# A change to a kernel

A Trainium2 kernel in raw Bass. Each change is traced through the code before it is run; then its result is given, and at the end why.

## The inputs

From the reference program:

~~~python
D_MODEL = 1024
BATCH = 1
SEQ = 1024
DEPTH = 1
CHUNK = 64
Q_BLOCK = 128
EPS = 1e-6
DA_HEADS = 4
DA_HEAD_DIM = 64
DA_V_DIM = 2 * DA_HEAD_DIM
DA_WIDTH = DA_HEADS * DA_V_DIM
ALIBI_MAX = 8.0
RET_HEADS = 4
RET_QK_DIM = 64
RET_V_DIM = 128
RET_WIDTH = RET_HEADS * RET_V_DIM
MIX_WIDTH = DA_WIDTH + RET_WIDTH
DA_Q_COLS = DA_HEADS * 2 * DA_HEAD_DIM
DA_K_COLS = DA_HEADS * 2 * DA_HEAD_DIM
DA_V_COLS = DA_WIDTH
RET_Q_COLS = RET_HEADS * RET_QK_DIM
RET_K_COLS = RET_HEADS * RET_QK_DIM
RET_V_COLS = RET_WIDTH
RET_G_COLS = RET_WIDTH
IN_COLS = DA_Q_COLS + DA_K_COLS + DA_V_COLS + RET_Q_COLS + RET_K_COLS + RET_V_COLS + RET_G_COLS
MOE_GROUPS = 4
MOE_EXPERTS_PER_GROUP = 8
MOE_EXPERTS = MOE_GROUPS * MOE_EXPERTS_PER_GROUP
MOE_TOP_K = 2
MOE_HIDDEN = 512
MOE_BLOCK = 128
N_MIXERS = 4
D_FF = 4 * D_MODEL
RMS_EPS = 1e-6
CONV_KERNEL = 31
SHORT_CONV = 3
FOX_HEADS = 16
FOX_HEAD_DIM = D_MODEL // FOX_HEADS
GLA_HEADS = 4
GLA_DK = D_MODEL // 2
GLA_DV = D_MODEL
def setup_inputs(seed=0):
    out = dict(first_inputs(seed))
    for name, value in second_inputs(seed + 1).items():
        if name != "x":
            out[name + "_2"] = value
    return out
def setup_inputs(seed=0):
    import zlib
    import numpy as np
    out = dict(_drawn_inputs(seed))
    spreads = {}
    factors = {'da_lambda_q2': 8.0,
     'router_group_b': 4.538,
     'router_expert_b': 3.091,
     'a_b_in_2': 4.532,
     'a_ln_b_2': 5.151,
     'a_b_out_2': 3.086}
    for name, (base, spread) in spreads.items():
        noise = np.random.default_rng([zlib.crc32(name.encode()), seed]).standard_normal(out[name].shape)
        drawn = base * np.exp(spread * noise) if base else spread * noise
        out[name] = __import__('jax').numpy.asarray(drawn.astype(out[name].dtype))
    for name, factor in factors.items():
        out[name] = (out[name] * factor).astype(out[name].dtype)
    return out
~~~

## The kernel

This version passes the check below. Parts that the changes do not touch are left out, as marked.

~~~python
import math
from contextlib import ExitStack
import numpy as np
import concourse.bass as bass
from concourse import mybir
F32 = mybir.dt.float32
F16 = mybir.dt.float16
BF16 = mybir.dt.bfloat16
I32 = mybir.dt.int32
ALU = mybir.AluOpType
ACT = mybir.ActivationFunctionType
AX = mybir.AxisListType
P = 128
S = 1024
D = 1024
TT = S // P
KT = D // P
NH = 4
DH = 64
DV = 128
CHUNK = 64
EPS = 1e-6
NE = 32
NG = 4
EG = NE // NG
HID = 512
DFF = 4 * D
TAPS = 31
LAMBDA_INIT = 0.8 - 0.6 * math.exp(-0.3 * 0)
WS = 64.0
IWS = 1.0 / WS
UC = 512
UK = 4
SLOTS = 4
BLK_MAX = NE + 15
NOVER = BLK_MAX - NE
PH = 4
CG = P // PH
MC = S // PH
ND = 9
NCG = D // (P // PH)
WD = ND * P
DENSE_A = 16
def constants():
    p = np.arange(P)
    slopes = 2.0 ** (-8.0 * np.arange(1, NH + 1) / NH)
    lg = np.log1p(-(2.0 ** (-5.0 - np.arange(NH))))
    rel = p[None, :] - p[:, None]
    by_bank = [0, 2, 1, 3]
    dec = np.where(rel[:, None, :] >= 0, np.exp(lg[None, :, None] * np.maximum(rel, 0)[:, None, :]), 0.0) * DH ** -0.5
    dec = dec[:, by_bank]
    kdec = np.repeat(np.exp(lg[None, :] * (P - 1 - p)[:, None]) * DH ** -0.5, DH, axis=1)
    head_of = lambda t: 2 * t + (p // DH)
    qdec = np.stack([np.where((p // DH == h % 2)[:, None], np.exp(lg[h] * (p + 1.0))[None, :], 0.0)
                     for h in range(NH)], axis=1)
    cdec = np.stack([np.repeat(np.exp(lg[head_of(t)] * P)[:, None], DV, axis=1) for t in range(2)], axis=1)
# ... lines 57 to 63 stand in the diff
                     for s in slopes], axis=1)
    half = np.concatenate([np.eye(P), corr.reshape(P, -1), np.triu(np.ones((P, P)), 1), np.ones((P, P))],
                          axis=1).astype(np.float32)
    half = np.ascontiguousarray((half.view(np.uint32) >> 16).astype(np.uint16)).view(np.float32)
    pos_k = np.stack([np.arange(S) - (S - P), np.ones(S)])
    pos_q = np.stack([np.repeat(slopes, P), np.concatenate([-s * p for s in slopes])])
    pos = np.zeros((P, S + NH * P), np.float16)
    pos[0:2] = np.concatenate([pos_k, pos_q], axis=1)
    blk = (p[:, None] // (P // PH) == p[None, :] // (P // PH)).astype(np.float32)
    return {"c_blk": blk, "c_ret": ret.astype(np.float32), "c_misc": misc.astype(np.float32), "c_half": half, "c_pos": pos}
RET_COLS = NH * P + NH * DH + NH * P + 2 * DV
M_ID, M_IO, M_IOB = 0, P, 2 * P
M_REV = M_IOB + BLK_MAX + 1
M_TOK = M_REV + NE
M_EPS = M_TOK + TT
M_ONE = M_EPS + 1
MISC_COLS = M_ONE + P
class Chain:
    def __init__(self, engine, sem, base=0):
        self.engine, self.sem, self.n, self.base = engine, sem, 0, base
    def done(self, instruction):
        self.n += 1
        instruction.then_inc(self.sem, 1)
        self.engine.wait_ge(self.sem, self.base + self.n)
def build(nc, a, out):
    with ExitStack() as ctx:
        def sb(name, cols, dt=F32, rows=P):
            return ctx.enter_context(nc.sbuf_tensor(name, [rows, cols], dt))
        def sem(name):
            return ctx.enter_context(nc.semaphore(name))
        H = sb("resid", TT * D)[:, :].rearrange("p (t d) -> p t d", t=TT)
        XTF = sb("xt", 2 * KT * S // 2)
        XH = XTF[:, 0:4096].bitcast(F16).rearrange("p (k t) -> p k t", k=KT)
        XL = XTF[:, 4096:8192].bitcast(F16).rearrange("p (k t) -> p k t", k=KT)
        stage = sb("stage", SLOTS * UK * UC)
        split = sb("split", SLOTS * 2 * UK * UC, F16)
        AR = sb("arena", 12288)
        xnf = sb("xn", 2 * D)
        xn = xnf[:, :].rearrange("p (b d) -> p b d", b=2)
        junk = sb("junk", D)
        gb = sb("gb", D)
        misc = sb("misc", MISC_COLS)
        halfw = sb("half", 7 * P // 2)
        Z = sb("zone", 2304)
        cols = sb("cols", 512)
        ident = misc[:, M_ID:M_ID + P]
        eps = misc[:, M_EPS:M_EPS + 1]
        half = halfw[:, :].bitcast(BF16)
        identb = half[:, 0:P]
        corr = half[:, P:P + NH * P].rearrange("p (h k) -> p h k", h=NH)
        tri = half[:, 5 * P:6 * P]
        onesb = half[:, 6 * P:7 * P]
        ret = Z[:, 0:RET_COLS]
        decT = ret[:, 0:512].rearrange("p (b c) -> p b c", b=2)
        kdec = ret[:, 512:768]
        qdec = ret[:, 768:1280].rearrange("p (t j c) -> p t j c", t=2, j=2)
        cdec = ret[:, 1280:1536]
        pos = Z[:, RET_COLS:RET_COLS + (S + NH * P) // 2].bitcast(F16)
        pos_k = pos[:, 0:S]
        pos_q = pos[:, S:S + NH * P].rearrange("p (h q) -> p h q", h=NH)
        ss = cols[:, 0:8]
        std = cols[:, 8:16]
        rstd = cols[:, 16:24]
        ss4, std4, rst4 = cols[:, 24:28], cols[:, 28:32], cols[:, 32:36]
        lsum, lexp, neglam = cols[:, 36:38], cols[:, 38:40], cols[:, 40:41]
        c1 = cols[:, 41:42]
        negmax, rows_sum, rows_rec = cols[:, 64:128], cols[:, 128:192], cols[:, 192:256]
        ssA, stdA, rstA = cols[:, 256:288], cols[:, 288:320], cols[:, 320:352]
        subg = cols[:, 384:512]
        wk = cols[:, 64:80].rearrange("p (k t) -> p k t", k=2)
        tok_of = cols[:, 96:96 + BLK_MAX + 1].bitcast(I32)
        idx2 = cols[:, 144:146].bitcast(I32)
        idx = [cols[:, 144 + i:145 + i].bitcast(I32) for i in range(2)]
        dest_of = cols[:, 164:164 + BLK_MAX + 1].bitcast(I32)
        dst = [cols[:, 212 + i:213 + i].bitcast(I32) for i in range(2)]
        over_e = cols[0:1, 146:146 + NOVER + 1].bitcast(I32)
        n_over = cols[0:1, 162:163].bitcast(I32)
# ... lines 141 to 183 left out
        xn_rows = nc.dram_tensor("xn_rows", (S, D), F32, kind="Internal").ap()
        y_rows = nc.dram_tensor("y_rows", (2 * S, D), F32, kind="Internal").ap()
        x2_rows = nc.dram_tensor("x2_rows", (S, D), F32, kind="Internal").ap()
# ... lines 187 to 266 left out
        s_gx = [sem(f"x_gathered{i}") for i in range(2)]
# ... lines 268 to 276 left out
        s_sx = sem("store_index_column")
        s_rows = sem("gather_rows_cleared")
        s_gi = sem("first_gathers_issued")
# ... lines 280 to 287 left out
        s_ys = [sem(f"y_stored{i}") for i in range(2)]
# ... lines 289 to 398 left out
        def xt_hi(act, r, t):
            act.wait_ge(s_tr, TT * r + t + 1)
            dst = xh2(t) if r == 4 else XH[:, :, t * P:(t + 1) * P]
            nc.scalar.activation(dst, tpair(t % 2), ACT.Copy).then_inc(s_xh, 1)
# ... lines 403 to 414 left out
        def chunk_dest(c, ft, tk):
            tok = slice(tk * 512, tk * 512 + 512)
            return [lambda: (QR if ft < 2 else KR)[:, ft % 2, tok], lambda: VR[:, tk, :], lambda: SG[:, tk, :],
                    lambda: (QQ[0][:, ft, tok], ql(ft)[:, tok]), lambda: (KK[0][:, ft, tok], KL0[:, ft, tok]),
# ... lines 419 to 438 left out
        def expert_load(sp, kind, e):
            s0 = {"up": 0, "gate": 2, "down": 4}[kind]
            for i in range(2):
                s = s0 + i
                src = a["w_" + kind][bass.ds(2 * e + i, 1), :, :].rearrange("o p c -> (o p) c")
                if not (isinstance(e, int) and BASE[s] + e == 0):
# ... lines 445 to 447 left out
        def expert_hi(act, s, e):
            act.wait_ge(s_wl[s], 16 * (BASE[s] + 1) + 16 * e)
            if not (isinstance(e, int) and e == 0):
# ... lines 451 to 456 left out
        def expert_product(pe, bank, s0, e, lh, ll, done, between=None):
# ... lines 458 to 543 left out
        def mlp_hi(act, s, c):
            act.wait_ge(s_wl[s], 16 * (RM + 1) + 16 * c)
            if isinstance(c, int) and c == 0:
# ... lines 547 to 578 left out
            off[0] += n
            if len(shape) == 2:
                return v.rearrange("p (a b) -> p a b", a=shape[0])
            if len(shape) == 3:
                return v.rearrange("p (a b c) -> p a b c", a=shape[0], b=shape[1])
            return v
        BIG = 1e38
        rL = work(TT * 36, TT, 36)
        rG, rE = rL[:, :, 0:NG], rL[:, :, NG:NG + NE]
        rgm, rgx = work(TT), work(TT)
        rgo = work(TT * NG, TT, NG)
        rex = work(TT * NG, TT, NG)
        rEm = work(TT * NE, TT, NE)
        rtmp = work(TT * NE, TT, NE)
        roh = [work(TT * NE, TT, NE) for _ in range(2)]
        rm = [work(TT), work(TT)]
        rix = work(2 * TT, 2, TT)
        rde, rgs = work(TT), work(TT)
        rM = work(TT * NE // 2).bitcast(BF16).rearrange("p (t e) -> p t e", t=TT)
        rex_t = work(1)
        rcmp = work(NE)
        rexb = work(P // 2).bitcast(BF16)
        rthr = work(8)
        rrank, rbq, rst_ = work(2 * TT, 2, TT), work(2 * TT, 2, TT), work(2 * TT, 2, TT)
        rblk, rpos, rv = work(2 * TT, 2, TT), work(2 * TT, 2, TT), work(2 * TT, 2, TT)
        rc7 = work(2 * TT * 7, 2 * TT, 7)
        rinc = work(NE)
        rov = work((NOVER + 1) * NE, NOVER + 1, NE)
        rbe = work(NOVER + 1)
        row = work(2 * TT, 2, TT)
        rsec = work(BLK_MAX + 1)
        off[0] = 2700
        rA = work(2 * TT * P // 2).bitcast(F16).rearrange("p (n c) -> p n c", n=2 * TT)
        rB = junk[:, 0:TT * (BLK_MAX + 1)].bitcast(F16).rearrange("p (n c) -> p n c", n=2 * TT)
        def bc(ap, n):
            return ap.unsqueeze(2).to_broadcast([P, ap.shape[1], n])
        def router(dve, ch):
            V_ = nc.vector
            io, iob = misc[:, M_IO:M_IO + P], misc[:, M_IOB:M_IOB + BLK_MAX + 1]
            rev = misc[:, M_REV:M_REV + NE]
            tok = misc[:, M_TOK:M_TOK + TT]
            dve.wait_ge(s_lg, 1)
            ch.done(V_.scalar_tensor_tensor(
                out=rL, in0=PS[:, 0, 0:TT * 36].rearrange("p (t c) -> p t c", t=TT), scalar=IWS,
                in1=rb.unsqueeze(1).to_broadcast([P, TT, 36]), op0=ALU.mult, op1=ALU.add))
            ch.done(V_.tensor_reduce(rgm, rG, AX.X, ALU.max))
            ch.done(V_.tensor_tensor(rex, rG, bc(rgm, NG), ALU.subtract))
            V_.tensor_scalar(rgo, rex, 0.0, None, ALU.is_ge).then_inc(s_rd, 1)
            dve.wait_ge(s_rd, 1)
            ch.done(V_.tensor_tensor(rgo, rgo, rev[:, NE - NG:NE].unsqueeze(1).to_broadcast([P, TT, NG]), ALU.mult))
            ch.done(V_.tensor_reduce(rgx, rgo, AX.X, ALU.max))
            ch.done(V_.tensor_tensor(rgo, rgo, bc(rgx, NG), ALU.is_equal))
            rE4 = [rE[:, :, g * EG:(g + 1) * EG] for g in range(NG)]
            for g in range(NG):
                V_.tensor_tensor(rEm[:, :, g * EG:(g + 1) * EG], rE4[g], bc(rgo[:, :, g], EG), ALU.mult)
            ch.done(V_.tensor_scalar(rtmp[:, :, 0:NG], rgo, BIG, -BIG, ALU.mult, ALU.add))
            for g in range(NG):
                part = rEm[:, :, g * EG:(g + 1) * EG]
                i = V_.tensor_tensor(part, part, bc(rtmp[:, :, g], EG), ALU.add)
            ch.done(i)
            for k in range(2):
                if k:
                    ch.done(V_.scalar_tensor_tensor(out=rEm, in0=roh[0], scalar=-BIG, in1=rEm,
                                                    op0=ALU.mult, op1=ALU.add))
                ch.done(V_.tensor_reduce(rm[k], rEm, AX.X, ALU.max))
                ch.done(V_.tensor_tensor(roh[k], rEm, bc(rm[k], NE), ALU.is_ge))
                ch.done(V_.tensor_tensor(roh[k], roh[k], rev.unsqueeze(1).to_broadcast([P, TT, NE]), ALU.mult))
                ch.done(V_.tensor_reduce(rix[:, k, :], roh[k], AX.X, ALU.max))
                ch.done(V_.tensor_tensor(roh[k], roh[k], bc(rix[:, k, :], NE), ALU.is_equal))
            V_.tensor_tensor(rde, rm[1], rm[0], ALU.subtract).then_inc(s_rd, 1)
            ch.done(V_.tensor_scalar(rix, rix, -1.0, float(NE), ALU.mult, ALU.add))
            V_.tensor_tensor(rM, roh[0], roh[1], ALU.add).then_inc(s_rt, 1)
            dve.wait_ge(s_rx, 2)
            ch.done(V_.tensor_reduce(rgs, rex, AX.X, ALU.add))
            ch.done(V_.tensor_scalar(rm[0], rde, 1.0, None, ALU.add))
            ch.done(V_.tensor_tensor(rgs, rgs, rm[0], ALU.mult))
            ch.done(V_.reciprocal(wk[:, 0, :], rgs))
# ... lines 656 to 662 stand in the diff
            for k in range(2):
# ... lines 664 to 670 stand in the diff
            ch.done(V_.tensor_reduce(rbq.rearrange("p k t -> p (k t)"), rc7, AX.X, ALU.add))
            ch.done(V_.scalar_tensor_tensor(out=rpos, in0=rbq, scalar=-float(P), in1=rrank,
                                            op0=ALU.mult, op1=ALU.add))
            for k in range(2):
                V_.tensor_scalar(row[:, k, :], tok, float(k * S - 2 * S), None, ALU.add)
            dve.wait_ge(s_rp, 2)
            for k in range(2):
                ch.done(V_.tensor_tensor(rtmp, PS[:, 3, 0:NE].unsqueeze(1).to_broadcast([P, TT, NE]), roh[k],
                                         ALU.mult))
                ch.done(V_.tensor_reduce(rst_[:, k, :], rtmp, AX.X, ALU.add))
            ch.done(V_.tensor_copy(rinc, PS[:, 3, NE:2 * NE]))
            ch.done(V_.tensor_tensor(rv, rst_, rbq, ALU.add))
            ch.done(V_.tensor_tensor(rv, rv, rix, ALU.subtract))
            ch.done(V_.tensor_scalar(rblk, rbq, 0.0, None, ALU.is_gt))
            ch.done(V_.scalar_tensor_tensor(out=rv, in0=rv, scalar=float(NE - 1), in1=rblk,
                                            op0=ALU.add, op1=ALU.mult))
            ch.done(V_.tensor_tensor(rblk, rv, rix, ALU.add))
            V_.tensor_tensor(rA, io.unsqueeze(1).to_broadcast([P, 2 * TT, P]),
                             bc(rpos.rearrange("p k t -> p (k t)"), P), ALU.is_equal)
            ch.done(V_.tensor_tensor(rB, iob.unsqueeze(1).to_broadcast([P, 2 * TT, BLK_MAX + 1]),
                                     bc(rblk.rearrange("p k t -> p (k t)"), BLK_MAX + 1), ALU.is_equal))
            for k in range(2):
                i = V_.tensor_tensor(rB[:, k * TT:(k + 1) * TT, :], rB[:, k * TT:(k + 1) * TT, :],
                                     bc(row[:, k, :], BLK_MAX + 1), ALU.mult)
            i.then_inc(s_rt, 1)
            dve.wait_ge(s_rp, 3)
            rows = PS[:, 0, 0:BLK_MAX + 1]
            ch.done(V_.tensor_scalar(rsec, rows, -float(S), -float(S), ALU.is_ge, ALU.mult))
            V_.scalar_tensor_tensor(out=idx2, in0=rows[:, 0:2], scalar=2.0 * S, in1=rsec[:, 0:2],
                                    op0=ALU.add, op1=ALU.add)
            V_.scalar_tensor_tensor(out=tok_of, in0=rows, scalar=2.0 * S, in1=rsec, op0=ALU.add, op1=ALU.add)\
                .then_inc(s_slots, 1)
            V_.tensor_scalar(dest_of, rows, 2.0 * S, None, ALU.add)
            ch.done(V_.tensor_tensor(rov[0:1], rinc[0:1, :].unsqueeze(1).to_broadcast([1, NOVER + 1, NE]),
                                     iob[0:1, 0:NOVER + 1].unsqueeze(2).to_broadcast([1, NOVER + 1, NE]),
                                     ALU.is_le))
            ch.done(V_.tensor_reduce(rbe[0:1, :], rov[0:1], AX.X, ALU.add))
            V_.tensor_scalar(over_e, rbe[0:1, :], float(NE - 1), None, ALU.min)
            V_.tensor_copy(n_over, rinc[0:1, NE - 1:NE]).then_inc(s_slots, 1)
        @block.sync
        def _(sp):
            for t in range(TT):
                sp.dma_start(H[:, t, :], a["x"][t]).then_inc(s_x[t], 16)
                if t == 0:
                    sp.dma_start(misc[:, :], a["c_misc"]).then_inc(s_misc, 16)
                    sp.dma_start(gb[:, :], a["gains"][0:1, :].to_broadcast([P, D])).then_inc(s_gain, 16)
                if t in (1, 2):
                    load_unit(sp, t - 1)
            for n in range(2, 4):
                load_unit(sp, n)
            sp.dma_start(halfw[:, :], a["c_half"]).then_inc(s_const, 16)
            sp.dma_start(ret, a["c_ret"]).then_inc(s_const, 16)
            sp.dma_start(pos, a["c_pos"]).then_inc(s_const, 16)
            sp.dma_start(subg, a["subln_g"].to_broadcast([P, DV])).then_inc(s_const, 16)
            for j in range(4):
                sp.dma_start(lam_in[:, j * DH:(j + 1) * DH], a["lambdas"][j:j + 1, :].to_broadcast([P, DH]))\
                    .then_inc(s_const, 16)
            for n in range(4, DENSE_A):
                load_unit(sp, n)
            for t in range(TT):
                sp.wait_ge(s_tr, TT + t + 1)
                sp.dma_start(H[:, t, :], a["x"][t]).then_inc(s_x[t], 16)
            sp.dma_start(rw, a["router_w"]).then_inc(s_router_w, 16)
            sp.dma_start(rb, a["router_b"].to_broadcast([P, NG + NE])).then_inc(s_router_w, 16)
            sp.dma_start(gb[:, :], a["gains"][1:2, :].to_broadcast([P, D])).then_inc(s_gain, 16)
            expert_load(sp, "gate", 0)
            def body(e, q, first, last):
                expert_load(sp, "up", e)
                if first and q == 0:
                    expert_load(sp, "down", e)
                if not (last and q):
                    expert_load(sp, "gate", e + 1)
                if not (first and q == 0):
                    expert_load(sp, "down", e)
            pairs(body, sp)
            def over(j):
                e = sp.value_load(over_e[:, bass.ds(j, 1)], min_val=0, max_val=NE - 1)
                sp.wait_ge(s_wh[4], NE)
                sp.wait_ge(s_wo[4], NE)
                for u in range(6):
                    w = a[("w_gate", "w_up", "w_down")[u // 2]]
                    sp.dma_start(wO, w[bass.ds(2 * e + u % 2, 1), :, :].rearrange("o p c -> (o p) c"))\
                        .then_inc(s_ow, 16)
                    sp.wait_ge(s_ou, 6 * j + u + 1)
                sp.sem_inc(s_seen, 1)
# ... lines 756 to 763 left out
            for t in range(TT):
                if t >= 4:
                    sp.wait_ge(s_cmb, 2 * (t - 3))
                for k in range(2):
                    sp.dma_start(YG[t % 4][k], y_rows[k * S + t * P:k * S + (t + 1) * P, :]).then_inc(s_yg[t % 4], 16)
# ... lines 769 to 773 left out
            for m in range(SLOTS, 8):
                load_b(sp, m)
            sp.wait_ge(s_xn, 4 * TT)
            sp.dma_start(bo, a["gains"][5:6, :].to_broadcast([P, D])).then_inc(s_bo, 16)
            def phased(k):
                sp.wait_ge(s_cu, gated_done(k))
                for q in range(PH):
                    for s in range(PH):
                        sp.dma_start(U4[CG * s:CG * s + CG, PH * k + q, :], UN[k][CG * q:CG * q + CG, s, :])                            .then_inc(s_rb[k], 16)
            for k in range(4):
                phased(k)
            for m in range(8, 12):
                load_b(sp, m)
            for k in range(4, KT):
                phased(k)
            sp.wait_ge(s_x2s, 16 * TT)
            x2_phase = x2_rows.rearrange("(h p r) d -> r h p d", h=2, r=PH)
            for k in range(KT):
                sp.wait_ge(s_cl, k + 1)
                rows_back(sp, k, range(2), s_rb[k])
                sp.dma_start(H[:, k, :], x2_phase[k // 2, k % 2]).then_inc(s_x[k], 16)
            sp.dma_start(gb[:, :], a["gains"][4:5, :].to_broadcast([P, D])).then_inc(s_gain, 16)
            def body(c, last):
                for s in range(SLOTS):
                    sp.wait_ge(s_wh[s], RM + c)
                    sp.wait_ge(s_wo[s], RM + c)
                    src = a["w_mlp"][bass.ds(SLOTS * c + s, 1), :, :].rearrange("o p c -> (o p) c")
                    sp.dma_start(wstage(s), src).then_inc(s_wl[s], 16)
            mlp_chunks(sp, body)
            out_phase = out.rearrange("(h p r) d -> r h p d", h=2, r=PH)
            for t in range(TT):
                for n in range(2):
                    j = 8 + 2 * t + n
                    sp.wait_ge(s_free[j % 4], G_MLP + 6 * (NC - 1) + j // 4 + 1)
                sp.dma_start(out_phase[t // 2, t % 2], H[:, t, :]).then_inc(s_out, 16)
            sp.wait_ge(s_out, 16 * TT)
        @block.gpsimd
        def _(pool):
            nc.gpsimd.memset(zero, 0.0).then_inc(s_zero, 1)
            for b in range(4):
                pool.wait_ge(s_free[b], 8)
            pool.dma_start(QQ[1][high, :, :], QQ[0][high, :, :]).then_inc(s_mv, 16)
            for h in range(NH):
                pool.dma_start(QQ[1][low, h, :], ql(h)[high, :]).then_inc(s_mv, 16)
            pool.wait_ge(s_mv, 16 * 5)
            for h in range(NH):
                pool.dma_start(QQ[0][high, h, :], ql(h)[low, :]).then_inc(s_mv, 16)
            for b in range(4):
                pool.wait_ge(s_free[b], 10)
            for half in (low, high):
                pool.dma_start(KK[1][half, :, :], KK[0][high, :, :]).then_inc(s_mv, 16)
                for h in range(NH):
                    pool.dma_start(kl(1, h)[half, :], KL0[high, h, :]).then_inc(s_mv, 16)
            pool.wait_ge(s_mv, 16 * 19)
            pool.dma_start(KK[0][high, :, :], KK[0][low, :, :]).then_inc(s_mv, 16)
            pool.dma_start(KL0[high, :, :], KL0[low, :, :]).then_inc(s_mv, 16)
            for i in range(2):
                n = 14 + i
                pool.wait_ge(s_wh[n % SLOTS], n // SLOTS + 1)
                nc.gpsimd.tensor_scalar(wstage(n % SLOTS), wstage(n % SLOTS), WS, None, ALU.mult).then_inc(s_sc, 1)
                pool.wait_ge(s_sc, i + 1)
                nc.gpsimd.tensor_tensor(wlo(n % SLOTS), wstage(n % SLOTS), whi(n % SLOTS), ALU.subtract)\
                    .then_inc(s_wo[n % SLOTS], 1)
            for t in range(TT):
                pool.wait_ge(s_xn, 2 * TT + t + 1)
                pool.dma_start(xn_rows[t * P:(t + 1) * P, :], xn[:, t % 2, :]).then_inc(s_xs[t % 2], 16)
            for i in range(2):
                pool.wait_ge(s_xs[i], 16 * TT // 2)
            pool.wait_ge(s_lg, 1)
            nc.gpsimd.memset(XTF[:, 0:2048], 0.0).then_inc(s_rows, 1)
            pool.wait_ge(s_rows, 1)
            pool.wait_ge(s_slots, 1)
            pool.wait_ge(s_tr, 3 * TT)
            def gather(e, q):
                if not (isinstance(e, int) and e < 2):
                    nc.gpsimd.tensor_copy(idx[q], tok_of[:, bass.ds(e, 1)]).then_inc(s_ix, 1)
                    pool.wait_ge(s_ix, e - 1)
# ... lines 851 to 869 stand in the diff
            gather(2, 0)
            def body(e, q, first, last):
                if not last:
                    pool.wait_ge(s_xt, e + 2)
                    gather(e + 3, 1 - q)
                if not (first and q == 0):
                    store(e - 1, 1 - q)
            pairs(body, pool)
            store(NE - 1, 1)
            for i in range(2):
                pool.wait_ge(s_ys[i], 16 * NE // 2)
            pool.wait_ge(s_gx[0], 16 * (NE // 2 + 1))
            def over(j):
                nc.gpsimd.tensor_copy(idx[0], tok_of[:, bass.ds(j + NE, 1)]).then_inc(s_oix, 1)
                pool.wait_ge(s_oix, j + 1)
                pool.sem_inc(s_seen, 1)
                pool.indirect_dma_start(out=XO, out_offset=None, in_=xn_rows,
                                        in_offset=bass.IndirectOffsetOnAxis(ap=idx[0], axis=0),
                                        bounds_check=S - 1, oob_is_err=False).then_inc(s_ox, 16)
                pool.wait_ge(s_oy, j + 1)
                nc.gpsimd.tensor_copy(dst[0], dest_of[:, bass.ds(j + NE, 1)]).then_inc(s_sx, 1)
                pool.wait_ge(s_sx, j + NE + 1)
                pool.sem_inc(s_seen, 1)
                pool.indirect_dma_start(out=y_rows, out_offset=bass.IndirectOffsetOnAxis(ap=dst[0], axis=0),
                                        in_=y[0], in_offset=None,
                                        bounds_check=2 * S - 1, oob_is_err=False).then_inc(s_oys, 16)
                pool.wait_ge(s_oys, 16 * j + 16)
                pool.sem_inc(s_seen, 1)
            overflow(pool, over)
            pool.sem_inc(s_moe, 1)
            for n in range(NCG):
                if n == 0:
                    pool.wait_ge(s_x2, 1)
                if n >= 2:
                    pool.wait_ge(s_cwo, n - 1)
                pool.dma_start(wst[n % 2], a["conv_taps"][n]).then_inc(s_cw[n % 2], 16)
            for k in range(KT):
                pool.wait_ge(s_cl, k + 1)
                if k >= 2:
                    pool.wait_ge(s_zp[k % 2], 16 * PH * 2 * (k // 2))
                rows_back(pool, k, range(2, PH), s_zp[k % 2])
        @block.scalar
        def _(act):
            ch = Chain(act, s_act)
            act.wait_ge(s_zero, 1)
            ch.done(nc.scalar.activation(std[:, 0:1], zero[:, 0:1], ACT.Sqrt))
            act.wait_ge(s_misc, 16)
            for t in range(TT + 1):
                if t < TT:
                    act.wait_ge(s_x[t], 16)
                    norm_stats(act, ch, t)
                if t:
                    xt_hi(act, 0, t - 1)
                if t in SPLIT_AT:
                    split_hi(act, SPLIT_AT.index(t))
            def chunk(c):
                for g, ft, tk in chunk_groups(c):
                    if c == 2:
                        act.wait_ge(s_full[g % 4], g // 4 + 1)
                        if tk >= 2:
                            act.wait_ge(s_free[(g - 2) % 4], (g - 2) // 4 + 1)
                        nc.scalar.activation(xn[:, 0, (tk % 2) * 512:(tk % 2) * 512 + 512], PS[:, g % 4, :],
                                             ACT.Sigmoid, scale=IWS).then_inc(s_sig, 1)
                    elif c in (3, 4):
                        act.wait_ge(s_full[g % 4], g // 4 + 1)
                        nc.scalar.activation(chunk_dest(c, ft, tk)[0], PS[:, g % 4, :], ACT.Copy,
                                             scale=CHUNK_SCALE[c]).then_inc(s_qk, 1)
                    elif g % 2 == 0:
                        act.wait_ge(s_full[g % 4], g // 4 + 1)
                        nc.scalar.activation(chunk_dest(c, ft, tk), PS[:, g % 4, :], ACT.Copy,
                                             scale=CHUNK_SCALE[c]).then_inc(s_free[g % 4], 1)
                if c != 2:
                    for n in (2 * c + 4, 2 * c + 5):
                        split_hi(act, n)
            for c in range(3):
                chunk(c)
                if c == 0:
# ... lines 947 to 1024 left out
            def body(e, q, first, last):
# ... lines 1026 to 1042 left out
                if not (first):
                    act.wait_ge(s_ys[q], 8 * e if q == 0 else 8 * (e - 1))
# ... lines 1045 to 1052 left out
            def over(j):
# ... lines 1054 to 1060 left out
                act.wait_ge(s_ys[0], 16 * NE // 2)
                nc.scalar.activation(y[0], PT[:, 2:4, :].rearrange("p b c -> p (b c)"), ACT.Copy).then_inc(s_oy, 1)
                act.wait_ge(s_oys, 16 * j + 16)
                act.sem_inc(s_seen, 1)
# ... lines 1065 to 1166 left out
        def _(dve):
# ... lines 1168 to 1237 left out
                        out=H[:, n, 512 + h * DV:512 + (h + 1) * DV], in0=PT[:, 2 + n % 2, hs],
                        scalar=rst4[:, h:h + 1], in1=SG[:, n, hs], op0=ALU.mult, op1=ALU.mult)
                i.then_inc(s_rmix, 1)
            for n in range(TT + 1):
                if n < TT:
                    masked(n)
                if n:
                    update(n - 1)
                    mix(n - 1)
            for n in (8, 9):
                split_lo(dve, n)
            for c in range(3, 6):
                chunk(c)
            def row_max(b, m):
                W = P * (BLOCKS[b][1] + 1)
                dve.wait_ge(s_as, 2 * b + m + 1)
                nc.vector.tensor_reduce(negmax[:, 2 * b + m:2 * b + m + 1], SC(m)[:, 0:W], AX.X, ALU.max,
                                        negate=True).then_inc(s_amx, 1)
            def subtract_map(q):
                W = P * (BLOCKS[q][1] + 1)
                dve.wait_ge(s_ae, 2 * q + 2)
                ch.done(nc.vector.reciprocal(rows_rec[:, 2 * q:2 * q + 2], rows_sum[:, 2 * q:2 * q + 2]))
                ch.done(nc.vector.tensor_scalar(c1, rows_sum[:, 2 * q:2 * q + 1], rows_rec[:, 2 * q + 1:2 * q + 2],
                                                neglam, ALU.mult, ALU.mult))
                p0, p1 = PB(q, 0)[:, 0:W], PB(q, 1)[:, 0:W]
                nc.vector.scalar_tensor_tensor(out=p0, in0=p1, scalar=c1, in1=p0,
                                               op0=ALU.mult, op1=ALU.add).then_inc(s_aa, 1)
            def late_evac(q):
                i = BLOCKS[q][1]
                if i >= 4:
                    dve.wait_ge(s_at, q + 1)
                    if q >= 2:
                        dve.wait_ge(s_ao, q - 1)
                    nc.vector.tensor_copy(aT(q % 2)[:, 4:i + 1, :], tpair(0)[:, 4:i + 1, :]).then_inc(s_aed, 1)
            for b in range(NB + 2):
                if b < NB:
                    row_max(b, 0)
                if 1 <= b <= NB:
                    subtract_map(b - 1)
                if b < NB:
                    row_max(b, 1)
                if b >= 2:
                    late_evac(b - 2)
            dve.wait_ge(s_std, TT + 1)
            ch.done(nc.vector.reciprocal(rstA, stdA))
            dve.wait_ge(s_rmix, TT)
            for t in range(TT + 1):
                if t < TT:
                    xn_wait(dve, 1, t)
                    for h in range(NH):
                        hs = slice(h * DV, (h + 1) * DV)
                        i = nc.vector.scalar_tensor_tensor(
                            out=xn[:, t % 2, hs], in0=H[:, t, hs], scalar=rstA[:, h * TT + t:h * TT + t + 1],
                            in1=subg, op0=ALU.mult, op1=ALU.mult)
                    i.then_inc(s_xn, 1)
                if t:
                    xt_lo(dve, 1, t - 1)
            dve.wait_ge(s_router_w, 32)
            ch.done(nc.vector.tensor_scalar(rwh, rw, WS, None, ALU.mult))
            nc.vector.scalar_tensor_tensor(out=rwl, in0=rw, scalar=WS, in1=rwh, op0=ALU.mult, op1=ALU.subtract)\
                .then_inc(s_rws, 1)
            dve.wait_ge(s_gain, 32)
            for t in range(TT + 2):
                if t < TT:
                    dve.wait_ge(s_x[t], 32)
                    for c in range(2):
                        g = 48 + 2 * t + c
                        dve.wait_ge(s_full[g % 4], g // 4 + 1)
                        nc.vector.scalar_tensor_tensor(out=H[:, t, c * 512:c * 512 + 512], in0=PS[:, g % 4, :],
                                                       scalar=IWS, in1=H[:, t, c * 512:c * 512 + 512],
                                                       op0=ALU.mult, op1=ALU.add).then_inc(s_free[g % 4], 1)
                if 1 <= t <= TT:
                    if t >= 3:
                        dve.wait_ge(s_xs[(t - 1) % 2], 16 * ((t - 1) // 2))
                    norm_scale(dve, ch, 2, t - 1, TT + 1 + t)
                if t >= 2:
                    xt_lo(dve, 2, t - 2)
# ... lines 1315 to 1321 stand in the diff
                dve.wait_ge(s_xeh, e + 1)
                nc.vector.tensor_tensor(xel[q], tpair(0), xeh[q], ALU.subtract).then_inc(s_xel, 1)
            for q in range(2):
                xe_lo(q, q)
            expert_lo(dve, 4, 0)
            for i in range(2):
                expert_lo(dve, 2 + i, 1)
            def body(e, q, first, last):
                dve.wait_ge(s_u, e + 1)
                dve.wait_ge(s_t, e + 1)
                if not (first and q == 0):
                    dve.wait_ge(s_ht, e)
                nc.vector.scalar_tensor_tensor(out=hbuf, in0=PS[:, 2, :], scalar=IWS, in1=tbuf,
                                               op0=ALU.mult, op1=ALU.mult).then_inc(s_h, 1)
                expert_lo(dve, 5, e)
                if not (last and q):
                    expert_lo(dve, 0, e + 1)
                dve.wait_ge(s_hh, e + 1)
                nc.vector.tensor_tensor(hTl, PS[:, 3, :].rearrange("p (k t) -> p k t", k=4), hTh, ALU.subtract)\
                    .then_inc(s_hl, 1)
                if not (last and q):
                    expert_lo(dve, 1, e + 1)
                if not last:
                    xe_lo(e + 2, q)
                    for s in (2, 3):
                        expert_lo(dve, s, e + 2)
                if not (last and q):
                    expert_lo(dve, 4, e + 1)
            pairs(body, dve)
            def over(j):
                dve.wait_ge(s_os, j + 1)
                nc.vector.tensor_tensor(sO, PS[:, 0, :], sO, ALU.mult).then_inc(s_og, 1)
                dve.wait_ge(s_og, j + 1)
                dve.wait_ge(s_ou, 6 * j + 4)
                nc.vector.tensor_tensor(hO, PS[:, 1, :], sO, ALU.mult).then_inc(s_oh, 1)
            overflow(dve, over)
            for m in range(SLOTS):
                lo_b(dve, m)
            dve.wait_ge(s_gain, 64)
            for t in range(TT + 3):
                if t < TT:
                    dve.wait_ge(s_yg[t % 4], 32 * (t // 4 + 1))
                    for k in range(2):
                        nc.vector.scalar_tensor_tensor(out=H[:, t, :], in0=YG[t % 4][k], scalar=wk[:, k, t:t + 1],
                                                       in1=H[:, t, :], op0=ALU.mult, op1=ALU.add).then_inc(s_cmb, 1)
                        dve.wait_ge(s_cmb, 2 * t + k + 1)
                if 1 <= t <= TT:
                    u = t - 1
                    dve.wait_ge(s_std, 2 * TT + 1 + first_dev(u))
                    ch.done(nc.vector.reciprocal(rstd[:, u:u + 1], std[:, u:u + 1]))
                    nc.vector.scalar_tensor_tensor(out=H[:, u, :], in0=H[:, u, :], scalar=rstd[:, u:u + 1],
                                                   in1=gb[:, :], op0=ALU.mult, op1=ALU.mult).then_inc(s_x2, 1)
                if 2 <= t <= TT + 1:
                    u = t - 2
                    dve.wait_ge(s_std, 2 * TT + 1 + second_dev(u))
                    ch.done(nc.vector.reciprocal(rstd[:, u:u + 1], std[:, u:u + 1]))
                    xn_wait(dve, 3, u)
                    nc.vector.scalar_tensor_tensor(out=xn[:, u % 2, :], in0=H[:, u, :], scalar=rstd[:, u:u + 1],
                                                   in1=gm, op0=ALU.mult, op1=ALU.mult).then_inc(s_xn, 1)
                if t >= 3:
                    xt_lo(dve, 3, t - 3)
            dve.wait_ge(s_tab, 32)
            ch.done(nc.vector.tensor_scalar(b64, b_in[:, 0:8], WS, None, ALU.mult))
            def taps_lo(n):
                dve.wait_ge(s_cwh, n + 1)
                if n >= 3:
                    dve.wait_ge(s_cf, n - 2)
                nc.vector.scalar_tensor_tensor(out=wcl[n % 3], in0=wst[n % 2], scalar=WS, in1=wch[n % 3],
                                               op0=ALU.mult, op1=ALU.subtract).then_inc(s_cwo, 1)
            def gated(p):
                k, th = GATED[p]
                g = 64 + 2 * p
                dve.wait_ge(s_free[g % 4], g // 4 + 1)
                dve.wait_ge(s_full[(g + 1) % 4], (g + 1) // 4 + 1)
                nc.vector.scalar_tensor_tensor(out=ub[p % 2], in0=tokens_by_phase(g + 1), scalar=b64[:, k:k + 1],
                                               in1=ub[p % 2], op0=ALU.add, op1=ALU.mult)\
                    .then_inc(s_free[(g + 1) % 4], 1)
# ... lines 1399 to 1506 left out
        def _(pe):
# ... lines 1508 to 1586 left out
            def att_scores(b, m):
# ... lines 1588 to 1592 left out
                for c0 in range(0, W, 512):
# ... lines 1594 to 1598 left out
                    j = nc.tensor.matmul(o, pos_q[:, h, :], pos_k[:, S - W + c0:S - W + c0 + n],
# ... lines 1600 to 1671 left out
            for n in range(2 * TT):
                i = nc.tensor.matmul(PS[:, 0, 0:BLK_MAX + 1], rA[:, n, :], rB[:, n, :],
                                     start=n == 0, stop=n == 2 * TT - 1)
            i.then_inc(s_rp, 1)
            def x_transposes(e, q):
                pe.wait_ge(s_gx[q], 16 * (e // 2 + 1) if isinstance(e, int) else 8 * (e - q) + 16)
                if not (isinstance(e, int) and e == 0):
# ... lines 1679 to 1842 left out
def by_phase(v):
    return np.tile(v.reshape(NCG, P // PH).T, (PH, 1))
def taps_layout(w):
    c = np.arange(P // PH)
    u = w.reshape(TAPS, NCG, P // PH)
    t = np.zeros((NCG, PH, P // PH, ND, PH, P // PH), w.dtype)
# ... lines 1849 to 1855 left out
def expert_layout(w):
    return np.concatenate([unit_layout(v) for v in w])
def kernel(**inputs):
    import concourse.bacc as _bacc
    from concourse.bass_utils import run_bass_kernel_spmd as _run
    f = {k: np.ascontiguousarray(v) for k, v in inputs.items()}
# ... lines 1862 to 1865 left out
    w_a = np.concatenate([w_in[2 * c:2 * c + 2] for c in order] + [unit_layout(f["w_out"][0])])
    arrays = {
        "x": f["x"].reshape(TT, P, D),
        "gains": np.concatenate([f["attn_norm_g"], f["ffn_norm_g"], f["final_norm_g"][None], f["mix_norm_2"],
                                 f["mlp_norm_2"], f["a_b_out_2"]]),
        "lambdas": np.concatenate([f["da_lambda_q1"], f["da_lambda_k1"], f["da_lambda_q2"], f["da_lambda_k2"]]),
        "subln_g": f["da_subln_g"],
        "w_dense_a": w_a,
        "router_w": np.concatenate([f["router_group_w"][0], f["router_expert_w"][0]], axis=1)
        .reshape(KT, P, NG + NE).transpose(1, 0, 2).reshape(P, -1),
        "router_b": np.concatenate([f["router_group_b"], f["router_expert_b"]], axis=1),
        "conv_tables": np.concatenate([by_channel(f["a_b_in_2"]), by_phase(f["a_conv_b_2"]),
                                       by_phase(f["a_ln_g_2"]), by_phase(f["a_ln_b_2"])], axis=1),
        "conv_taps": taps_layout(f["a_conv_w_2"][0]),
        "w_dense_b": np.concatenate([w_ai[4:6], w_ai[0:2], w_ai[6:8], w_ai[2:4], unit_layout(f["a_w_out_2"][0])]),
        "w_mlp": np.concatenate([unit_layout(f["mlp_w1_2"][0]).reshape(NCH, 2, P, UK * UC),
# ... lines 1882 to 1890 left out
    for name, value in arrays.items():
        value = np.ascontiguousarray(value)
# ... lines 1893 to 1895 left out
    out = nc.dram_tensor("out_0", (S, D), F32, kind="ExternalOutput").ap()
    build(nc, aps, out)
    r = _run(nc, [sent], core_ids=[0])
    return r.results[0]["out_0"].reshape(1, S, D)
~~~

## The check

Each version is built for the chip and then run in the instruction-level simulator with its race detector on. The run must end, and the outputs must be finite and agree with the reference within bounds. A version can fail by a data race, a semaphore race, a deadlock, NaN or inf, wrong values, a read of memory that it has not written, or a refusal by the build. The simulator fills memory that was never written with NaN and refuses most reads of bytes that still belong to an earlier tile. The race detector takes semaphore waits and drains, with what follows from them, as order. Queue order serves between TensorE's matmuls and transposes, except in the row-tile case below; on another engine it does not order a compute instruction's write after an earlier compute instruction's read, whatever the distance. It also counts as data races, when nothing orders them, two engines on one PSUM bank and 32-partition quadrant, reads included; two matmuls from different row tiles of one tiling mode into one bank and quadrant; and two Pool instructions in which different Q7 cores both read or both write the same 16 partitions, the cores being counted from each operand's start partition. A wait on an engine's compute instruction covers its earlier compute instructions. Most reads of SBUF or PSUM bytes last written under another tensor's name are refused, padding included.

## Change 1, to the kernel above

~~~diff
--- before.py
+++ after.py
@@ -57,7 +57,8 @@
     ret = np.concatenate([dec.reshape(P, -1), kdec, qdec.reshape(P, -1), cdec.reshape(P, -1)], axis=1)
     ar = lambda n: np.tile(np.arange(n, dtype=np.float64), (P, 1))
     tok = np.arange(TT)[None, :] * P + p[:, None]
-    misc = np.concatenate([np.eye(P), ar(P), ar(BLK_MAX + 1), NE - ar(NE), tok,
+    rank = (p // 32 % 2 * 4 + p % 4) * 16 + p // 64 * 8 + p // 4 % 8
+    misc = np.concatenate([np.eye(P), np.tile(rank.astype(np.float64), (P, 1)), ar(BLK_MAX + 1), NE - ar(NE), tok,
                            np.full((P, 1), EPS), np.ones((P, P))], axis=1)
     k, q = p[None, :], p[:, None]
     corr = np.stack([np.where(k // CHUNK > q // CHUNK, -1e30, np.where(k > q, -2.0 * s * (k - q), 0.0))
@@ -656,7 +657,7 @@
             ch.done(V_.tensor_tensor(wk[:, 1, :], wk[:, 0, :], rde, ALU.mult))
             dve.wait_ge(s_rp, 1)
             ch.done(V_.tensor_copy(rex_t[0:NE, :], PS[0:NE, 2, 0:1]))
-            ch.done(V_.tensor_scalar(rcmp[0:NE, 0:7], io[0:NE, 1:8], float(P), rex_t[0:NE, :], ALU.mult, ALU.is_lt))
+            ch.done(V_.tensor_scalar(rcmp[0:NE, 0:7], iob[0:NE, 1:8], float(P), rex_t[0:NE, :], ALU.mult, ALU.is_lt))
             ch.done(V_.tensor_reduce(rex_t[0:NE, :], rcmp[0:NE, 0:7], AX.X, ALU.add))
             V_.tensor_scalar(rexb[0:NE, :], misc[0:NE, M_ONE:M_ONE + P], rex_t[0:NE, :], None, ALU.mult)\
                 .then_inc(s_rt, 1)
@@ -664,7 +665,7 @@
                 ch.done(V_.tensor_tensor(rtmp, PS[:, 1, 0:TT * NE].rearrange("p (t e) -> p t e", t=TT), roh[k],
                                          ALU.mult))
                 ch.done(V_.tensor_reduce(rrank[:, k, :], rtmp, AX.X, ALU.add))
-            ch.done(V_.tensor_scalar(rthr[:, 0:7], io[:, 1:8], float(P), None, ALU.mult))
+            ch.done(V_.tensor_scalar(rthr[:, 0:7], iob[:, 1:8], float(P), None, ALU.mult))
             rank = rrank.rearrange("p k t -> p (k t)")
             ch.done(V_.tensor_tensor(rc7, bc(rank, 7), rthr[:, 0:7].unsqueeze(1).to_broadcast([P, 2 * TT, 7]),
                                      ALU.is_ge))
@@ -851,19 +852,19 @@
                     pool.sem_inc(s_seen, 1)
                 pool.indirect_dma_start(out=XG[q], out_offset=None, in_=xn_rows,
                                         in_offset=bass.IndirectOffsetOnAxis(ap=idx[q], axis=0),
-                                        bounds_check=S - 1, oob_is_err=False).then_inc(s_gx[q], 16)
+                                        bounds_check=S - 1, oob_is_err=False,
+                                        engine_sem=s_gi).then_inc(s_gx[q], 16)
             def store(e, q):
+                nc.gpsimd.tensor_copy(dst[q], dest_of[:, bass.ds(e, 1)]).then_inc(s_sx, 1)
+                pool.wait_ge(s_sx, e + 1)
                 pool.wait_ge(s_y[0], e + 1)
                 pool.wait_ge(s_y[1], e + 1)
-                nc.gpsimd.tensor_copy(dst[q], dest_of[:, bass.ds(e, 1)]).then_inc(s_sx, 1)
-                pool.wait_ge(s_sx, e + 1)
                 pool.sem_inc(s_seen, 1)
                 pool.indirect_dma_start(out=y_rows, out_offset=bass.IndirectOffsetOnAxis(ap=dst[q], axis=0),
                                         in_=y[q], in_offset=None,
                                         bounds_check=2 * S - 1, oob_is_err=False).then_inc(s_ys[q], 16)
             gather(0, 0)
             gather(1, 1)
-            pool.sem_inc(s_gi, 1)
             pool.wait_ge(s_slots, 2)
             pool.wait_ge(s_xt, 1)
             pool.wait_ge(s_gx[0], 16)
@@ -1315,7 +1316,7 @@
             for i in range(2):
                 expert_lo(dve, 2 + i, 0)
             router(dve, ch)
-            dve.wait_ge(s_gi, 1)
+            dve.wait_ge(s_gi, 2)
             for i in range(2):
                 expert_lo(dve, i, 0)
             def xe_lo(e, q):
~~~

### Trace

1. The diff, hunk by hunk.
- Hunk 1: the columns `M_IO:M_IO + P` of `misc` change from `ar(P)` to a row `rank`, tiled over the partitions. The shape is unchanged.
- Hunks 2 and 3: the thresholds for `rcmp` and `rthr` read `iob[:, 1:8]` in place of `io[:, 1:8]`.
- Hunk 4a: the indirect DMA of `gather` gains `engine_sem=s_gi`.
- Hunk 4b: in `store`, the copy into `dst[q]` and its wait on `s_sx` move ahead of the two `s_y` waits.
- Hunk 4c: `pool.sem_inc(s_gi, 1)` after the first two gathers is removed.
- Hunk 5: VectorE waits for `s_gi >= 2` in place of 1.

2. Is `rank` a permutation of 0..127? Write p in bits. `p // 32 % 2 * 4 + p % 4` takes bit 5 and bits 1:0 and gives 0..7, times 16. `p // 64 * 8` takes bit 6. `p // 4 % 8` takes bits 4:2. All seven bits are used once. So p=0 gives 0, p=1 gives 16, p=4 gives 1, p=32 gives 64, p=64 gives 8 and p=127 gives 7·16+8+7=127. The map is a bijection, and the column offsets `M_IOB` onward do not move.

3. Readers of `io`. The printed reader that remains is `rA = is_equal(io, rpos)`. Here `rpos = rrank - 128·rbq` lies in 0..127, so each slot still matches exactly one column c, the one with rank(c) = rpos. The matmul of `rA` with `rB` then puts the row code on partition c of `PS[:, 0, 0:48]`. Both `tok_of` and `dest_of` come from the same `rows`, so gather and scatter use the same permuted partition. Empty partitions hold 0 in `rows`, so `rsec` = -1024, `tok_of` = 1024 and `dest_of` = 2048, both beyond their bounds and skipped. Filled rows are no longer a prefix of the partitions, but each token row is independent through the printed expert code. Other readers of `M_IO` would sit in lines left out; none is printed.

4. Hunks 2 and 3. `iob` is `ar(BLK_MAX + 1)`, 48 columns, so `iob[:, 1:8]` is 1..7, the values `io[:, 1:8]` held before. The constant DMA on `s_misc` writes those bytes under the name `misc`. Values and operand legality are the same.

5. The `s_gi` arithmetic. Before, one increment existed and the wait was for 1. Now every call of `gather` carries `s_gi`: gather(0,0), gather(1,1), gather(2,0), then gather(e+3) in the loop, 33 in all by the final wait `s_gx[0] >= 16·17`. The Trainium skill does not say what `engine_sem` adds. The new wait value 2 fits one increment per gather. Can the third increment meet the wait? With one per gather, values 1 and 2 come from gathers 0 and 1, issued by the same Pool queue. Gather 2 stands behind `pool.wait_ge(s_slots, 2)`, `s_xt >= 1` and `s_gx[0] >= 16`, so gather 0 has landed before it. For the count to reach 2 without gather 1, gather 2's increment would have to overtake it. The semaphore counts on from a single engine with a single waiter at 2, as `s_sx` and `s_ix` do. No printed line gives a second incrementing engine, so no ambiguous wait follows from the printed code.

6. A cycle through `s_gi`? Gathers 0 and 1 need `s_rows`, `s_slots >= 1` and `s_tr >= 24`. `s_slots` comes from `router`, which VectorE runs before the wait, and `xt_lo(dve, 2, ·)` also precedes it. Neither gather waits on anything VectorE does after `s_gi`. The wait is reached and met.

7. Order lost with the removed `sem_inc`. It passed to VectorE everything Pool had waited on before it, `s_xs`, `s_lg`, `s_rows` and `s_tr >= 24` among them. The increment on gather 1 stands behind those same waits on the Pool queue, so VectorE inherits the same order. The body of `expert_lo` is left out. The dynamic loops use `s_seen` for some bookkeeping.

8. The moved copy in `store`: reading `dest_of`. Its writer is `V_.tensor_scalar(dest_of, ...)`, followed on VectorE by the copy that brings `s_slots` to 2. Pool waits `s_slots >= 2` before gather(2,0), ahead of every `store`. That read is ordered.

9. The moved copy: writing `dst[q]`. The previous reader of `dst[q]` is the scatter of store(e-2), which takes it as offset operand and completes on `s_ys[q]`. Loop by hand: body(0) makes no store; body(1) runs store(0,0); body(2) runs store(1,1); body(3) runs store(2,0), which rewrites `dst[0]`.
In the passing code store(2,0) first waits `s_y[0] >= 3` and `s_y[1] >= 3`. ScalarE, for e=2, waits `act.wait_ge(s_ys[q], 8 * e ...)` = `s_ys[0] >= 16`, which is the completion of store(0). The lines that increment `s_y` are left out, but this wait guards the rewriting of `y[q]`, which `s_y` reports. That chain put the copy after the scatter's read of `dst[0]`.

10. After the move, what precedes the copy in store(2,0)? In body(3): `pool.wait_ge(s_xt, 5)`, then gather(6,0) with its wait on `s_ix`. Earlier: store(1,1) with `s_y >= 2`. ScalarE's `if not (first)` skips the `s_ys` wait for e=0 and e=1, so `s_y >= 2` carries nothing about store(0).

11. Does `s_xt >= 5` carry it? That count means the transposes of expert 4 are done. They write `tpair(0)`, which `xe_lo` of expert 3 reads. VectorE runs `xe_lo(e + 2, q)` in its body e, so `xe_lo(3)` is in body 1, after `s_u`, `s_t`, `s_hh >= 2`. Expert 4's own `xe_lo` is in body 2, which puts its transposes before ScalarE's high copy for expert 4. ScalarE's wait on `s_ys[0] >= 16` comes late in its body 2, at line 1044 of a body running 1025 to 1052. The exact TensorE position is left out, but no printed line puts the transposes of expert 4 behind that wait.

12. Does the gather help? The `s_ix` wait covers earlier Pool engine instructions. The check states that queue order off TensorE does not order a compute instruction's write after an earlier compute instruction's read. The scatter signals only `s_ys[q]`, and it received no `engine_sem`. The gather's `s_gi` is never waited on by Pool. The Trainium skill, in "DMA: Bandwidth & Descriptors", names the completion semaphore as the ordering a kernel author has. Pool waits on `s_ys` only after the loop. The same holds mid-loop, store(16,0) against store(14,0), and at the end, store(31,1) against store(29,1), where only `s_y >= 31` precedes. ScalarE's e=30 wait is on `s_ys[0]`, not `s_ys[1]`.

13. Weighing. The permutation, thresholds and `s_gi` wait close on printed lines. The copy into `dst[0]` in store(2,0) has lost the chain through `s_y` to `s_ys[0]`, and no printed wait replaces it. The forecast is a write-after-read race on `dst[q]` between the Pool copy and the earlier scatter's offset read, first at e=2. A semaphore complaint on `s_gi` ranks below it.

Verdict before the run: it fails with a data race (chance of passing: 40 in 100).

### Result

The version failed with a data race.

~~~text
RaceCondition: Single-core race (core 0)
WRITE(cols) without proper synchronization with prior op READ(cols) that updates y_stored0 to 16, but this WRITE only waited on y_stored0 >= 0.
Prior Instruction I-851 :  PL DMACopy out=[dt.float32@y_rows_set:[[1024, 2048], [1, 1024]]] in=[dt.float32@arena_set+8192:[[12288, 128], [1, 1024]], dt.int32@cols_set+212:[[512, 128], [1, 1]], R[Pool_val_2047_849]] queue=qPoolDynamic mode=Copy oob_is_err=False cce_op=AluOpType.bypass single_packet=False ant_dge_precooked=False  update:S[y_stored0]+=16
Current Instruction I-903 :  PL TensorCopy out=[dt.int32@cols_set+212:[[512, 128], [1, 1]]] in=[dt.int32@cols_set:R[Pool_tmp_908][[512, 128], [1, 1]]]  update:S[store_index_column]++1
~~~

## Trying a fix

Steps 9 to 12 found this fault: `I-903` is the moved copy into `dst[0]` (`cols` at 212), `I-851` an earlier scatter still reading those offsets. `store` must wait on `s_ys[q]` for `8 * (e - q)`, its earlier scatters' sum, before the copy; this keeps the copy early.

~~~diff
--- before.py
+++ after.py
@@ -856,4 +856,6 @@
                                         engine_sem=s_gi).then_inc(s_gx[q], 16)
             def store(e, q):
+                if not (isinstance(e, int) and e < 2):
+                    pool.wait_ge(s_ys[q], 8 * (e - q))
                 nc.gpsimd.tensor_copy(dst[q], dest_of[:, bass.ds(e, 1)]).then_inc(s_sx, 1)
                 pool.wait_ge(s_sx, e + 1)
~~~

Store 2 waits for 16 on `s_ys[0]`, store 3 for 16 on `s_ys[1]`, store 31 for 240, each the full sum of earlier scatters. The next increment comes from Pool after the wait, and the awaited scatter is already issued, so neither a semaphore race nor a deadlock should follow. A wait for 0 in store 1 is possible if its index is a register. Left-out readers of `io` and the later `s_gi` increments remain smaller risks. Chance of passing: 85 in 100.

The patched version passed the check.

The run confirms that the race on `dst[q]` is gone; it was not a run on a chip. The patch cures the fault: for e≥2 the wait counts every earlier scatter on `s_ys[q]`. It gives up only the copy's overlap with the scatter of `e - 2`; the copy stays ahead of both `s_y` waits. The `rank` and `s_gi` hunks passed with it but were not tested alone.

## Why change 1 failed

The deciding rule comes from the check and the message: off TensorE, queue order does not order a compute instruction's write after an earlier compute instruction's or DMA's read, so the copy needs order from a wait, direct or inherited, or an explicit drain on Pool, and here no wait before it reaches the scatter's completion semaphore.

Before the change, the two `s_y` waits ahead of the copy likely carried that completion through ScalarE's wait on `s_ys[q]`; the lines incrementing `s_y` are left out. Harm on a chip is unsettled (not run).

The trace in hindsight. Steps 9 and 12 decided it.

One phrase in step 12 is false: "only `s_y >= 31` precedes". Pool has also waited `s_sx >= 31` and `s_xt >= 31` by then.

Steps 7, 9, 10 and 11 rested on left-out lines, and step 5 guessed one increment per gather. Step 11's "a body running 1025 to 1052" is unsupported: lines 1045 to 1052 are left out, so the end of ScalarE's body is not printed. The failing run settles step 11's doubt: `s_xt >= 5` carries nothing about that scatter. The patched version keeps `engine_sem=s_gi`, the wait for 2 and the `rank` permutation, so the lower-ranked `s_gi` complaint does not arise in the simulator. The later pairs of step 12 were not run without the added wait.

To carry over. When an engine's write to bytes that an earlier DMA reads, its offset column included, is moved ahead of waits, check that a remaining wait, direct or inherited, or for a Pool DMA an explicit drain on Pool, still proves that DMA complete.
